# A change to a kernel

A Trainium2 kernel in Tile. Each change is traced through the code before it is run; then its result is given, and at the end why.

## The inputs

From the reference program:

~~~python
D_MODEL = 1024
BATCH = 1
SEQ = 512
DEPTH = 1
ATTN_HEADS = 8
ATTN_KV_HEADS = 2
ATTN_HEAD_DIM = 128
IDX_HEADS = 4
IDX_HEAD_DIM = 64
TOPK_MAX = 256
Q_BLOCK = 128
ROPE_THETA = 500000.0
ROPE_FRACTION = 4
SSD_EXPAND = 2
SSD_D_INNER = SSD_EXPAND * D_MODEL
SSD_HEAD_DIM = 64
SSD_HEADS = SSD_D_INNER // SSD_HEAD_DIM
SSD_GROUPS = 4
SSD_STATE = 128
SSD_CONV = 4
SSD_CHUNK = 128
SSD_CONV_CH = SSD_D_INNER + 2 * SSD_GROUPS * SSD_STATE
MEM_LEN = 256
MEM_HEADS = 4
MEM_HEAD_DIM = D_MODEL // MEM_HEADS
PEER_HEADS = 8
PEER_N_KEYS = 128
PEER_N_EXPERTS = PEER_N_KEYS * PEER_N_KEYS
PEER_KEY_DIM = 128
PEER_TOPK = 16
PEER_TOKEN_BLOCK = 128
N_BRANCHES = 2
EPS = 1e-6
IN_SPLIT_SIZES = (
    ATTN_HEADS * ATTN_HEAD_DIM,
    ATTN_KV_HEADS * ATTN_HEAD_DIM,
    ATTN_KV_HEADS * ATTN_HEAD_DIM,
    IDX_HEADS * IDX_HEAD_DIM,
    IDX_HEAD_DIM,
    IDX_HEADS,
    SSD_D_INNER,
    SSD_CONV_CH,
    SSD_HEADS,
    N_BRANCHES * D_MODEL,
)
DEPTH_2 = 2
DIFF_HEADS = 4
def setup_inputs(seed=0):
    out = dict(first_inputs(seed))
    for name, value in second_inputs(seed + 1).items():
        if name != "x":
            out[name + "_2"] = value
    for name, value in third_inputs(seed + 2).items():
        if name != "x":
            out[name + "_3"] = value
    return out
def setup_inputs(seed=0):
    import zlib
    import numpy as np
    out = dict(_drawn_inputs(seed))
    spreads = {}
    factors = {}
    for name, (base, spread) in spreads.items():
        noise = np.random.default_rng([zlib.crc32(name.encode()), seed]).standard_normal(out[name].shape)
        drawn = base * np.exp(spread * noise) if base else spread * noise
        out[name] = __import__('jax').numpy.asarray(drawn.astype(out[name].dtype))
    for name, factor in factors.items():
        out[name] = (out[name] * factor).astype(out[name].dtype)
    return out
~~~

## The kernel

This version passes the check below. Parts that the changes do not touch are left out, as marked.

~~~python
import math
from contextlib import ExitStack, contextmanager
import numpy as np
import concourse.bass as bass
import concourse.tile as tile
from concourse import mybir
F32 = mybir.dt.float32
F32R = mybir.dt.float32r
BF16 = mybir.dt.bfloat16
I32 = mybir.dt.int32
U32 = mybir.dt.uint32
AF = mybir.ActivationFunctionType
ALU = mybir.AluOpType
AX = mybir.AxisListType
PSUM = bass.MemoryType.PSUM
DRAM = bass.MemoryType.DRAM
NEG = -1.0e30
T = 512
NT = 4
D = 1024
def make_consts():
# ... lines 22 to 27 left out
    out["c_sq"] = np.stack([ident, triu, negm], axis=1).reshape(128, 384)
# ... lines 29 to 56 left out
    out["c_d12"] = np.concatenate([d1, d2], axis=1).astype(f)
    out["c_iota"] = np.broadcast_to(np.arange(128, dtype=f)[None], (128, 128)).astype(f)
# ... lines 59 to 67 left out
def pack(I):
# ... lines 69 to 73 left out
    for n in ("norm_mix_g", "norm_cross_g", "norm_mem_g", "norm_ffn_g", "dt_bias", "a_log", "d_skip", "ssd_norm_g"):
# ... lines 75 to 78 left out
    g["w_idx"] = tpack(np.concatenate([w[:, 1536:1860], w[:, 6980:7012]], axis=1), 356)
# ... lines 80 to 83 left out
    for q in range(4):
        cols += list(range(q * 512, q * 512 + 512)) + list(range(2048 + q * 128, 2048 + q * 128 + 128))
        cols += list(range(2560 + q * 128, 2560 + q * 128 + 128))
    cols = np.array(cols)
    g["w_xbc"] = fpack(xbc[:, cols])
    cw = np.concatenate([a["conv_w"][0][:, 0, :], a["conv_b"]], axis=0)[:, cols]
# ... lines 90 to 92 left out
    ws = a["w_ssd_branch"][0].reshape(4, 512, 1024)
    g["w_ssd_branch"] = np.stack([
        fpack(ws[q]).reshape(4, 2, 128, 4, 128).transpose(0, 2, 1, 3, 4) for q in range(4)])
    g["w_out"] = tpack(a["w_out"][0], 512)
    g["w_cross_q"] = fpack(a["w_cross_q"][0])
    g["w_cross_k"] = fpack(a["w_cross_kv"][0][:, :1024])
    g["w_cross_v"] = tpack(a["w_cross_kv"][0][:, 1024:], 512)
    g["w_cross_out"] = tpack(a["w_cross_out"][0], 512)
# ... lines 101 to 106 stand in the diff
    g["w_even_f"] = fpack(np.concatenate([w[:, :1024], w[:, 1536:]], axis=1))
    g["w_even_v"] = tpack(w[:, 1024:1536], 512)
    g["diff_lambda"] = a["diff_lambda_2"][0].reshape(1, 256)
    g["diff_subln_g"] = a["diff_subln_g_2"]
    g["conv_w_2"] = a["conv_w_2"][0].reshape(3, 4, 128).transpose(2, 1, 0)
    g["w_out_even"] = tpack(a["w_out_even_2"][0], 512)
    g["w_odd"] = tpack(a["w_in_odd_2"][0], 512)
# ... lines 114 to 130 left out
    g["mla_norm"] = np.concatenate([a["mla_q_norm_3"], a["mla_kv_norm_3"]], axis=1)
# ... lines 132 to 140 left out
    for n in ("mla", "dil", "mem"):
        g[f"w_br_{n}"] = fpack(a[f"w_br_{n}_3"][0]).reshape(4, 2, 128, 4, 128).transpose(0, 2, 1, 3, 4)
    g["w_o"] = tpack(a["w_o_3"][0], 512)
    g["ln3"] = np.concatenate([a[f"ln{i}_{s}_3"] for i in (1, 2, 3) for s in ("g", "b")], axis=0)
    g.update(make_consts())
    return {k: np.ascontiguousarray(v) for k, v in g.items()}
class Build:
# ... lines 148 to 154 stand in the diff
        self.wsp = p("wsplit", 5)
# ... lines 156 to 161 stand in the diff
        self.ident, self.triu, self.negm = sq[:, 0], sq[:, 1], sq[:, 2]
        self.mhalf = self.const.tile([128, 16], F32, name="mhalf")
        nc.vector.memset(self.mhalf, -0.5)
    @contextmanager
    def pools(self, **kw):
        with ExitStack() as st:
            ps = {}
            for name, spec in kw.items():
                bufs, side = spec if isinstance(spec, tuple) else (spec, None)
                k = {"side": side} if side else {}
# ... lines 172 to 180 stand in the diff
        return (pool.tile(shape, F32R, name=tag + "h", tag=tag + "h"),
                pool.tile(shape, F32R, name=tag + "l", tag=tag + "l"))
    def split(self, h, l, src):
        self.nc.scalar.activation(h, src, AF.Copy)
        self.nc.vector.tensor_sub(l, src, h.bitcast(F32))
    def wload(self, src, k, n):
        raw = self.raw.tile([128, 1024], F32, name="wr", tag="wr")
        rv = raw[:, :k * n].rearrange("p (k n) -> p k n", k=k)
        self.nc.sync.dma_start(rv, src)
        h, l = self.pair(self.wsp, [128, 1024], "w")
        self.split(h[:, :k * n], l[:, :k * n], raw[:, :k * n])
        return (h[:, :k * n].rearrange("p (k n) -> p k n", k=k),
                l[:, :k * n].rearrange("p (k n) -> p k n", k=k))
    def mm3(self, ps, a, b, start, stop):
        mm = self.nc.tensor.matmul
        mm(ps, a[0], b[0], start=start, stop=False)
        mm(ps, a[0], b[1], start=False, stop=False)
# ... lines 198 to 209 stand in the diff
        for i in blocks:
            ws = [self.wload(wd[i, j], 2, nw) for j in range(kt // 2)]
            for t in tts:
                ps = self.psum()
                for k in range(kt):
                    w = ws[k // 2]
                    c = slice(t * 128, t * 128 + 128)
                    self.mm3(ps[:, :nw], (x[0][:, xk + k, c], x[1][:, xk + k, c]),
                             (w[0][:, k % 2], w[1][:, k % 2]), k == 0, k == kt - 1)
                evac(i, t, ps[:, :nw])
                yield
    def lin_f(self, *a, **k):
        for _ in self.g_lin_f(*a, **k):
            pass
    def lin_t(self, *a, **k):
        for _ in self.g_lin_t(*a, **k):
            pass
    def weave(self, main, fill, per):
        due = 0.0
        for _ in main:
            due += per
            while due >= 1.0:
                due -= 1.0
                next(fill, None)
        for _ in fill:
            pass
    def bcast(self, pool, src, n, tag, eng=None):
        t = pool.tile([128, n], F32, name=tag, tag=tag)
        (eng or self.nc.sync).dma_start(t, src[0].partition_broadcast(128))
        return t
    def xa(self):
        return self.pair(self.xap, [128, 8, 512], "xa")
    def dtile(self, shape, dt=F32):
        self.n_dram += 1
        return self.dram.tile(shape, dt, name=f"scratch{self.n_dram}")
    def transposes(self, srcs, rows=128):
        ps = self.psum("pt")
        for i, s in enumerate(srcs):
            self.nc.tensor.transpose(ps[:rows, i * 128:(i + 1) * 128], s, self.ident)
        return ps[:rows, :len(srcs) * 128]
    def rstd(self, ss, n, eps, w=1):
        r = self.sm(w, f"rstd{w}")
        self.nc.gpsimd.tensor_scalar(r, ss, 1.0 / n, eps, op0=ALU.mult, op1=ALU.add)
        self.nc.gpsimd.tensor_tensor(r, r, self.mhalf[:, :w], op=ALU.pow)
        return r
    def sumsq(self, pool, src, n, out=None):
        j = pool.tile([128, n], BF16, name="junk", tag="junk")
        ss = self.sm(1, "ss") if out is None else out
        self.nc.scalar.activation(j, src, AF.Square, accum_out=ss)
        return ss
    def to_f(self, src, dst, t, nk=8, k0=0):
        for h in range(0, nk, 4):
            m = min(4, nk - h)
            ps = self.transposes([src[:, (h + i) * 128:(h + i + 1) * 128] for i in range(m)])
# ... lines 264 to 273 stand in the diff
        r = self.rstd(self.sumsq(pool, f, D), D, eps)
        y = pool.tile([128, D], F32, name="xn", tag="xn")
        self.nc.vector.scalar_tensor_tensor(y, f, r, g, op0=ALU.mult, op1=ALU.mult)
        self.nc.vector.tensor_add(x[:, t], x[:, t], y)
    def layer_norm(self, src, dst, g, b, eps=1e-5):
        nc = self.nc
# ... lines 280 to 284 left out
        r = self.rstd(mv[:, 1:2], 1, eps)
        nc.vector.scalar_tensor_tensor(dst, src, mv[:, 0:1], g, op0=ALU.subtract, op1=ALU.mult)
        nc.vector.scalar_tensor_tensor(dst, dst, r, b, op0=ALU.mult, op1=ALU.add)
    def softmax(self, p, lg, scale, normalize=True):
        nc = self.nc
        m, s, r = self.sm(1, "smm"), self.sm(1, "sms"), self.sm(1, "smr")
        nc.vector.tensor_reduce(m, lg, axis=AX.X, op=ALU.max)
        nc.vector.tensor_scalar(m, m, -scale, None, op0=ALU.mult)
        nc.scalar.activation(p, lg, AF.Exp, bias=m, scale=scale, accum_out=s)
        nc.vector.reciprocal(r, s)
        if normalize:
            nc.vector.tensor_scalar(p, p, r, None, op0=ALU.mult)
        return s, r
    def rope(self, pool, v, nh, half, cos, sin, tag):
# ... lines 299 to 302 left out
        for d, (u, w) in zip(ts, ((x1, c), (x2, s), (x2, c), (x1, s))):
            nc.vector.tensor_tensor(d, u, w, op=ALU.mult)
        nc.vector.tensor_sub(x1, ts[0], ts[1])
        nc.vector.tensor_add(x2, ts[2], ts[3])
    def ffn(self, x, name, evac):
        nc, A = self.nc, self.A
        g, u, d = A["ffn_g" + name], A["ffn_u" + name], A["ffn_d" + name]
        with self.pools(ffp=2, fft=3) as (fp, ft):
            for lo in range(0, 22, 4):
                n = min(4, 22 - lo)
                f = self.pair(fp, [128, 4, 512], "f")
                for i in range(n):
                    sg = ft.tile([128, 512], F32, name="sg")
                    pr = ft.tile([128, 512], F32, name="pr")
                    self.lin_f(x, 8, g, [lo + i], lambda _, ps: nc.scalar.activation(sg, ps, AF.Silu))
                    self.lin_f(x, 8, u, [lo + i], lambda _, ps: nc.vector.tensor_mul(pr, sg, ps))
                    self.split(f[0][:, i], f[1][:, i], pr)
                for h in range(2):
                    ws = [self.wload(d[h, lo // 2 + j], 2, 512) for j in range(n // 2)]
                    for t in range(NT):
                        ps = self.psum()
                        c = slice(t * 128, t * 128 + 128)
                        for k in range(n):
                            w = ws[k // 2]
                            self.mm3(ps, (f[0][:, k, c], f[1][:, k, c]), (w[0][:, k % 2], w[1][:, k % 2]),
                                     k == 0, k == n - 1)
                        evac(t, h, lo == 0, ps)
    def t5_tiles(self, pool):
        nc, A = self.nc, self.A
        out = []
        with self.pools(t5=2) as tp:
# ... lines 334 to 339 left out
            for h in range(4):
                ps = self.psum()
# ... lines 342 to 344 left out
                d = self.dtile([128 * 384])
# ... lines 346 to 348 left out
                out.append(b)
# ... lines 350 to 352 left out
    def diff_mix(self, x, mix, bias, c31):
        nc, A = self.nc, self.A
        with self.pools(da=1, dw=1, dq=2, ds=6, dt=3) as (da, dw, dq, ds, dtp):
            dl = self.bcast(dw, A["diff_lambda"], 256, "dl")
# ... lines 357 to 360 left out
            nc.vector.tensor_reduce(lam2, pr, axis=AX.X, op=ALU.add)
# ... lines 362 to 365 left out
            nc.vector.tensor_scalar(nlam, nlam, -linit, None, op0=ALU.add)
            gs = self.bcast(da, A["diff_subln_g"], 128, "subln")
            nc.vector.tensor_scalar(gs, gs, 1.0 - linit, None, op0=ALU.mult)
# ... lines 369 to 373 left out
            def heads(h):
                q, k = self.pair(dq, [128, 512], "dq"), self.pair(dq, [128, 512], "dk")
                qk[h] = q, k
                yield from self.g_lin_f(x, 8, w, [h], lambda _, ps: self.split(q[0], q[1], ps))
                yield from self.g_lin_f(x, 8, w, [4 + h], lambda _, ps: self.split(k[0], k[1], ps))
            def gated_conv(i):
                z = dw.tile([128, 512], F32, name="gcz")
                y = dw.tile([128, 512], F32, name="gcy")
                yield from self.g_lin_f(x, 8, w, [12 + i], lambda _, ps: nc.scalar.activation(z, ps, AF.Copy))
                yield from self.g_lin_f(x, 8, w, [16 + i], lambda _, ps: nc.vector.tensor_mul(z, z, ps))
                nc.vector.tensor_scalar(y, z, cw[:, i, 2:3], None, op0=ALU.mult)
                for s in (1, 2):
                    nc.vector.scalar_tensor_tensor(y[:, s:], z[:, :512 - s], cw[:, i, 2 - s:3 - s], y[:, s:],
                                                   op0=ALU.mult, op1=ALU.add)
                yield from self.g_lin_f(x, 8, w, [8 + i], lambda _, ps: nc.vector.tensor_mul(y, y, ps))
                self.split(mix[0][:, 4 + i], mix[1][:, 4 + i], y)
            def attention(h):
                q, k = qk.pop(h)
                a = dq.tile([128, 4, 128], F32, name="ao")
                for qb in range(NT):
                    n = (qb + 1) * 128
                    c = slice(qb * 128, n)
                    ps = []
                    for m in range(2):
                        r = slice(64 * m, 64 * m + 64)
                        l = self.psum("pa")
                        w1 = max(n, 256)
                        self.mm3(l[:, :w1], (q[0][r, c], q[1][r, c]), (k[0][r, :w1], k[1][r, :w1]), True, True)
                        lg = ds.tile([128, 512], F32, name="lg")
                        w0 = max(0, n - 256)
                        if w0:
                            nc.vector.tensor_scalar(lg[:, :w0], l[:, :w0], 0.125, c31[:, h:h + 1], op0=ALU.mult, op1=ALU.add)
                        nc.vector.scalar_tensor_tensor(lg[:, w0:n], l[:, w0:n], 0.125, bias[h][:, 256 - (n - w0):],
                                                       op0=ALU.mult, op1=ALU.add)
                        ps.append((lg, self.softmax(lg[:, :n], lg[:, :n], 1.0, normalize=False)))
                    (p0, (s0, r0)), (p1, (_, r1)) = ps
                    nc.vector.scalar_tensor_tensor(r1, s0, nlam, r1, op0=ALU.mult, op1=ALU.mult)
                    nc.vector.scalar_tensor_tensor(p0[:, :n], p1[:, :n], r1, p0[:, :n], op0=ALU.mult, op1=ALU.add)
                    pt = dtp.tile([128, 512], F32, name="dpt")
                    nc.scalar.activation(pt[:, :n], self.transposes([p0[:, s * 128:s * 128 + 128] for s in range(qb + 1)]), AF.Copy)
                    o = self.psum("po")
                    for s in range(qb + 1):
                        sc, hc = slice(s * 128, s * 128 + 128), slice(h * 128, h * 128 + 128)
                        self.mm1(o[:, :128], pt[:, sc], v[:, s, hc], s == 0, s == qb)
                    nc.scalar.activation(a[:, qb], o[:, :128], AF.Copy, scale=r0)
                    yield
# ... lines 420 to 422 left out
                nc.vector.tensor_reduce(ss, sq, axis=AX.X, op=ALU.add)
# ... lines 424 to 426 left out
                self.split(mix[0][:, h], mix[1][:, h], self.transposes([a[:, t] for t in range(NT)]))
            self.lin_t(x, 8, A["w_even_v"], [0], 512, lambda _, t, ps: nc.scalar.activation(v[:, t], ps, AF.Copy))
            for _ in heads(0):
                pass
            def fill():
                for h in range(4):
                    if h < 3:
                        yield from heads(h + 1)
                    yield from gated_conv(h)
            def main():
                for h in range(4):
                    yield from attention(h)
            self.weave(main(), fill(), 1.34)
    def second_block(self, x):
        nc, A = self.nc, self.A
# ... lines 442 to 445 left out
        for layer in range(2):
# ... lines 447 to 450 left out
            xa = self.xa()
# ... lines 452 to 457 left out
            with self.pools(mixp=1) as mp:
# ... lines 459 to 465 left out
                with self.pools(nrm=2, ng=1) as (nrm, ng):
                    g = self.bcast(ng, g2[4 * layer + 1:4 * layer + 2], D, "g")
                    f = ng.tile([128, 4, D], F32, name="f")
                    def evac(i, t, ps):
# ... lines 470 to 474 left out
            xa = self.xa()
            with self.pools(accp=1) as ap:
# ... lines 477 to 479 left out
                acc = ap.tile([128, 4, D], F32, name="acc")
                def evac(t, h, first, ps):
# ... lines 482 to 491 left out
    def sgu_mix(self, x):
        nc, A = self.nc, self.A
        with self.pools(sg=1, sw=2) as (sg, sw):
# ... lines 495 to 506 left out
            def ev(i, t, ps):
                nc.scalar.activation(v[:, t, (i - 2) * 512:(i - 1) * 512], ps, AF.Gelu)
                if i == 3:
                    self.layer_norm(v[:, t], v[:, t], lg, lb)
                    self.split(vp[0][:, t], vp[1][:, t], v[:, t])
# ... lines 512 to 516 left out
            for g in range(8):
                c = slice(g * 128, g * 128 + 128)
                ps = self.psum()
                pv = ps.rearrange("p (n c) -> p n c", n=4)
# ... lines 521 to 542 left out
    def g_gates(self, x, pool, wd, tiles, gd):
        def ev(i, ps):
            o = pool.tile([128, 512], F32, name="fo")
            self.nc.scalar.activation(o, ps, AF.Sigmoid)
            self.nc.sync.dma_start(gd[i], o)
        yield from self.g_lin_f(x, 8, wd, tiles, ev)
    def dilated(self, x, out, gates):
        nc, A = self.nc, self.A
        sc = 128.0 ** -0.5
        with self.pools(dc=1, dq=2, dl=3) as (dc, dq, dl):
# ... lines 553 to 568 left out
            def attention(h):
                q0, k0, q12, k12, v = qkv.pop(h)
                slope = 2.0 ** (-8.0 * (h + 1) / 12.0)
                for r in range(NT):
# ... lines 573 to 581 left out
                    pt = dl.tile([128, 768], F32, name="pt3")
# ... lines 583 to 594 left out
    def mla(self, x, out, fill):
        nc, A = self.nc, self.A
        with self.pools(ma=1, mb=2) as (ma, mb), ExitStack() as st:
# ... lines 598 to 603 left out
            with self.pools(mc=1, md=2) as (mc, md):
                g = self.bcast(mc, A["mla_norm"], 512, "mlag")
                ct = mc.tile([128, 4, 544], F32, name="ct")
                def ev(i, t, ps):
                    nc.scalar.activation(ct[:, t, i * 272:(i + 1) * 272], ps, AF.Copy)
                    if i == 0:
                        return
                    y = md.tile([128, 512], F32, name="cn")
                    for b in range(2):
                        c = slice(256 * b, 256 * b + 256)
                        r = self.rstd(self.sumsq(md, ct[:, t, c], 256), 256, 1e-5)
                        nc.vector.scalar_tensor_tensor(y[:, c], ct[:, t, c], r, g[:, c], op0=ALU.mult, op1=ALU.mult)
                    self.to_f(y, cf, t, nk=4)
                    nc.vector.tensor_copy(kr[:, t], ct[:, t, 512:544])
                    self.rope(mb, kr[:, t:t + 1], 1, 16, cs[:, 0, t], cs[:, 1, t], "rk")
# ... lines 619 to 621 left out
            def main():
                for hb in range(2):
# ... lines 624 to 629 left out
                    def evk(i, t, ps):
                        pv = ps.rearrange("p (h e) -> p h e", h=4)
# ... lines 632 to 636 left out
                    for h in range(4):
# ... lines 638 to 642 left out
                        qt, kt = qk
                        for t in range(NT):
# ... lines 645 to 648 left out
                            _, r = self.softmax(p, ps, sc, normalize=False)
                            pt = mp.tile([128, 512], F32, name="mpt")
# ... lines 651 to 660 left out
    def mem_side(self, pool, src, wk, nk, wv, nv, g=None):
        nc = self.nc
        kt = self.pair(pool, [128, nk, 256], "memk")
        v = self.pair(pool, [128, 2, 512 * nv], "memv")
        with self.pools(msa=1, msb=2) as (ma, mb):
# ... lines 666 to 679 left out
    def mem_attention(self, q, kt, v, out, heads, tiles, scale):
        nc = self.nc
        with self.pools(pta=2, ptb=6) as (pa, pb):
            for h in range(heads):
                pt = self.pair(pa, [128, 2, 512], "mempt")
# ... lines 685 to 702 left out
    def third_block(self, x):
        nc, A = self.nc, self.A
        alpha = 2.0 ** 0.25
        def half_ffn(name):
            xa = self.xa()
# ... lines 708 to 710 left out
            def evac(t, h, first, ps):
# ... lines 712 to 721 left out
        xa = self.xa()
# ... lines 723 to 727 left out
        gd, md = self.dtile([24, 128, T]), self.dtile([2, 8, 128, T])
        wg = A["w_gates3"]
        with self.pools(fl3=4) as fl, ExitStack() as rst:
            def keep(b):
# ... lines 732 to 737 left out
            with self.pools(bro=1) as bo:
# ... lines 739 to 741 left out
                with self.pools(mm=1) as mp:
                    kt, v = self.mem_side(mp, A["mem_3"], A["w_mem_k"], 4, A["w_mem_v"], 1)
# ... lines 744 to 756 left out
            with norm(1) as ln:
                def evac(i, t, ps):
# ... lines 759 to 769 left out
        nc, A = self.nc, self.A
# ... lines 771 to 801 left out
    def dsa(self, x, ad):
        nc, A = self.nc, self.A
        sc = 128.0 ** -0.5
        with self.pools(sa=1, sb=2, sd=4) as (sa, sb, sd):
# ... lines 806 to 811 left out
            def ev(i, t, ps):
                if i < 2:
                    nc.scalar.activation(qk[:, t, i * 512:(i + 1) * 512], ps, AF.Copy)
                    self.rope(sa, qk[:, t, i * 512:(i + 1) * 512].rearrange("p (h e) -> p h e", e=128), 4, 16,
                              cos[:, t, :16], sin[:, t, :16], "rq")
                    return
                nc.scalar.activation(qk[:, t, 1024:], ps[:, :256], AF.Copy)
                nc.scalar.activation(v[:, t], ps[:, 256:], AF.Copy)
                self.rope(sa, qk[:, t, 1024:].rearrange("p (h e) -> p h e", e=128), 2, 16,
                          cos[:, t, :16], sin[:, t, :16], "rk")
# ... lines 822 to 865 left out
            kt = self.pair(sa, [128, 2, 512], "kt")
# ... lines 867 to 869 left out
            for qb in range(NT):
                n = (qb + 1) * 128
                for g in range(2):
# ... lines 873 to 878 left out
                    for j in range(4):
# ... lines 880 to 885 left out
                        pt = sd.tile([128, 512], F32, name="spt")
# ... lines 887 to 894 left out
    def mix_inputs(self, x, pool, xbcd, zd):
        nc, A = self.nc, self.A
        cv = pool.tile([128, 24, 5], F32, name="convw", bufs=1)
        nc.sync.dma_start(cv, A["conv"])
        def store(f, d):
            def ev(*a):
                o = pool.tile([128, 512], F32, name="fo")
                nc.scalar.activation(o, a[-1], f)
                nc.sync.dma_start(d(*a[:-1]), o)
# ... lines 904 to 930 left out
    def ssd(self, acc, xbcd, zd, scale):
        nc, A = self.nc, self.A
        with self.pools(ea=1, eb=2) as (ea, eb):
# ... lines 934 to 950 left out
            at = ea.tile([32, 512], F32, name="acst")
            nc.vector.tensor_copy(at, self.transposes([acs[:, c] for c in range(4)], 32))
            ad = self.dtile([32, 512])
            nc.sync.dma_start(ad, at)
# ... lines 955 to 957 left out
            def prepare(g, c):
                h8, cc = slice(g * 8, g * 8 + 8), slice(c * 128, c * 128 + 128)
# ... lines 960 to 972 left out
                ps = self.psum("pa")
# ... lines 974 to 986 left out
                if c < 3:
# ... lines 988 to 994 left out
                    ps = self.psum("pa")
# ... lines 996 to 1004 left out
            for n, (g, c) in enumerate(steps):
                if n < 15:
                    prepare(*steps[n + 1])
                cf, z, xt, dec, xd, y, sc, cd = ready.pop((g, c))
                h8, cc = slice(g * 8, g * 8 + 8), slice(c * 128, c * 128 + 128)
                if c == 0:
                    ng = self.bcast(ea, A["ssd_norm_g"][:, g * 512:(g + 1) * 512], 512, "ssdg")
                    yp = self.pair(ea, [128, 4, 512], "yp")
                yd = self.psum("po")
# ... lines 1014 to 1016 left out
                if c:
                    yo = self.psum("pa")
# ... lines 1019 to 1030 left out
                nc.gpsimd.tensor_mul(yv, yv, ng)
                self.to_f(yv, yp, c, nk=4)
                yield
                if c < 3:
                    continue
                for i in range(0, 8, 2):
                    w = self.wload(A["w_ssd_branch"][g, i // 2].rearrange("p a k n -> p (a k) n"), 8, 128)
                    for j in range(2):
                        ps = self.psum()
                        for k in range(4):
                            self.mm3(ps, (w[0][:, 4 * j + k], w[1][:, 4 * j + k]), (yp[0][:, k], yp[1][:, k]), k == 0, k == 3)
                        if g == 0:
                            nc.vector.tensor_copy(acc[:, i + j], ps)
                        else:
                            nc.vector.tensor_add(acc[:, i + j], acc[:, i + j], ps)
            s4 = self.sm(4, "ss4")
            nc.vector.tensor_reduce(s4, ssq, axis=AX.X, op=ALU.add)
            nc.vector.tensor_copy(scale, self.rstd(s4, 2048, 1e-6, 4))
    def first_mix(self):
        nc, A = self.nc, self.A
        xa = self.xa()
        with self.pools(nrm=2, ng=1) as (nrm, ng):
            g = self.bcast(ng, A["norm_mix_g"], D, "g")
            xi = ng.tile([128, 4, D], F32, name="xi")
            for t in range(NT):
                nc.sync.dma_start(xi[:, t], A["x"][t * 128:t * 128 + 128])
            self.rms_f(nrm, xi, g, xa)
        xbcd, zd, gd = self.dtile([24, 128, T]), self.dtile([4, 4, 128, 512]), self.dtile([16, 128, T])
        ad = self.dtile([8, 128, T])
        with ExitStack() as lst:
            dp, fl = lst.enter_context(self.pools(dtp=1, fl=4))
            self.dtr = dp.tile([128, 4, 32], F32, name="dtr")
            rs = dp.tile([128, 4], F32, name="rs")
            self.weave(self.dsa(xa, ad), self.mix_inputs(xa, fl, xbcd, zd), 40 / 46)
            acc = lst.enter_context(self.pools(acc1=1)).tile([128, 8, 512], F32, name="acc1")
            self.weave(self.ssd(acc, xbcd, zd, rs), self.g_gates(xa, fl, A["w_gates"], range(16), gd), 1.0)
            rd = self.dtile([T])
            nc.sync.dma_start(rd.rearrange("(c p) -> p c", p=128), rs)
            rb, mpool = lst.enter_context(self.pools(g2=1, mp1=1))
            rb = rb.tile([128, T], F32, name="rb")
            nc.sync.dma_start(rb, rd.partition_broadcast(128))
            at = self.xa()
            for k in range(8):
                r = fl.tile([128, 512], F32, name="fo")
                nc.sync.dma_start(r, ad[k])
                self.split(at[0][:, k], at[1][:, k], r)
            mp = self.pair(mpool, [128, 8, 512], "mp1")
            def ev(i, ps):
                s, u = (fl.tile([128, 512], F32, name="fo") for _ in range(2))
                nc.sync.dma_start(s, gd[8 + i])
                nc.sync.dma_start(u, gd[i])
                nc.gpsimd.tensor_mul(s, s, rb)
                nc.gpsimd.tensor_mul(s, s, acc[:, i])
                nc.vector.tensor_mul(u, u, ps)
                nc.vector.tensor_add(s, s, u)
                self.split(mp[0][:, i], mp[1][:, i], s)
            self.lin_f(at, 8, A["w_attn_branch"], range(8), ev)
            x = self.ctx.enter_context(self.pools(xp=(1, "right"))).tile([128, 4, D], F32, name="x")
            for t in range(NT):
# ... lines 1090 to 1092 left out
    def open_x(self):
        return self.ctx.enter_context(self.pools(xp=1)).tile([128, 4, D], F32, name="x")
    def residual(self, x):
        def evac(i, t, ps):
            o = x[:, t, i * 512:(i + 1) * 512]
            self.nc.vector.tensor_add(o, o, ps)
        return evac
    def cross(self, x):
        nc, A = self.nc, self.A
        with self.pools(cr=1) as cr:
            kt, v = self.mem_side(cr, A["mem"], A["w_cross_k"], 8, A["w_cross_v"], 2, A["norm_mem_g"])
            xa = self.xa()
            with self.pools(nrm=2, ng=1) as (nrm, ng):
                g = self.bcast(ng, A["norm_cross_g"], D, "g")
                self.rms_f(nrm, x, g, xa)
            q = self.pair(cr, [128, 8, 512], "cq")
            self.lin_f(xa, 8, A["w_cross_q"], range(8), lambda i, ps: self.split(q[0][:, i], q[1][:, i], ps))
            out = self.xa()
            for _ in self.mem_attention(q, kt, v, out, 4, 2, 256.0 ** -0.5):
                pass
# ... lines 1113 to 1168 stand in the diff
            keys = pool.tile([128, 8, 128], F32, name="keys")
            nc.sync.dma_start(keys, A["keys"][half])
            for j in range(8):
                i = 8 * half + j
                q = pool.tile([128, T], F32, name="pq")
                self.lin_f(x, 8, A["w_peer_q"], [i], lambda _, ps: nc.scalar.activation(q, ps, AF.Copy))
                ps = self.psum("pa")
                for t in range(NT):
                    c = slice(t * 128, t * 128 + 128)
                    self.mm1(ps[:, c], q[:, c], keys[:, j])
                s = pool.tile([128, NT, 128], F32, name="psc")
                nc.scalar.activation(s, ps.rearrange("p (t k) -> p t k", t=NT), AF.Copy)
                for t in range(NT):
                    self.top16(s[:, t], vals[:, t, i], idx[:, t, i])
    def top16(self, s, vals, idx):
        nc = self.nc
        nc.vector.max(vals[:, :8], s)
        nc.vector.max_index(idx[:, :8], vals[:, :8], s)
# ... lines 1187 to 1193 stand in the diff
            for t in range(NT):
                sc = pa.tile([128, 8, 16], F32, name="sc")
                ci = pa.tile([128, 8, 16], U32, name="ci")
                for h in range(8):
                    cand = pb.tile([128, 16, 16], F32, name="cand")
                    nc.vector.tensor_tensor(cand, vals[:, t, 2 * h, :, None].to_broadcast([128, 16, 16]),
                                            vals[:, t, 2 * h + 1, None, :].to_broadcast([128, 16, 16]), op=ALU.add)
                    self.top16(cand.rearrange("p a b -> p (a b)"), sc[:, h], ci[:, h])
                    yield
                g = pa.tile([128, 8, 16], F32, name="g")
# ... lines 1204 to 1206 left out
                nc.vector.tensor_reduce(s8, g, axis=AX.X, op=ALU.add)
                nc.vector.reciprocal(s8, s8)
                nc.vector.tensor_mul(g, g, s8[:, :, None].to_broadcast([128, 8, 16]))
                es = []
                ib = pa.tile([128, 16, 16], BF16, name="ib")
                nc.vector.tensor_copy(ib, idx[:, t])
                ibv = ib.rearrange("p (h two) i -> p h two i", two=2)
                for k in range(2):
                    pi = pa.tile([128, 8, 16], U32, name="pi")
                    nc.vector.tensor_scalar(pi, ci, *((4, None) if k == 0 else (15, None)),
                                            op0=ALU.logical_shift_right if k == 0 else ALU.bitwise_and)
                    pf = pa.tile([128, 8, 16], BF16, name="pf")
                    nc.vector.tensor_copy(pf, pi)
                    yield
                    e = pa.tile([128, 128], F32, name=f"e{k}")
                    for q in range(2):
                        hs = slice(4 * q, 4 * q + 4)
                        oh = pa.tile([128, 4, 16, 16], BF16, name="oh")
                        nc.vector.tensor_tensor(oh.rearrange("p h a b -> p (h a) b"),
                                                pf[:, hs].rearrange("p h a -> p (h a)")[:, :, None].to_broadcast([128, 64, 16]),
                                                io16[:, None, :].to_broadcast([128, 64, 16]), op=ALU.is_equal)
                        yield
                        for h in range(4):
                            nc.vector.tensor_tensor(oh[:, h], oh[:, h], ibv[:, 4 * q + h, k, None, :].to_broadcast([128, 16, 16]), op=ALU.mult)
# ... lines 1231 to 1238 stand in the diff
                for i in range(3):
                    nc.vector.tensor_copy(gwp[i][:, c], rem)
# ... lines 1241 to 1247 stand in the diff
                        oa = pb.tile([128, 4, 128], BF16, name="oa")
                        ob = pb.tile([128, 4, 128], BF16, name="ob")
                        for o, k in ((oa, 0), (ob, 1)):
                            nc.vector.tensor_tensor(o, iob[:, None, :].to_broadcast([128, 4, 128]),
                                                    eab[:, k, tok, None].to_broadcast([128, 4, 128]), op=ALU.is_equal)
                        ps = self.psum("pa")
                        obs = []
                        for i in range(3):
                            og = pb.tile([128, 4, 128], BF16, name=f"og{i}")
                            nc.gpsimd.tensor_tensor(og, ob, gwp[i][:, tok, None].to_broadcast([128, 4, 128]), op=ALU.mult)
                            obs.append(og)
# ... lines 1259 to 1262 left out
                        yield
                    nc.sync.dma_start(gd[u], gs)
    def first_block(self):
        nc, A = self.nc, self.A
# ... lines 1267 to 1269 left out
        with self.pools(nrm=2, ng=1) as (nrm, ng):
            g = self.bcast(ng, A["norm_final_g"], D, "g")
            for t in range(NT):
                r = self.rstd(self.sumsq(nrm, x[:, t], D), D, 1e-6)
                nc.vector.scalar_tensor_tensor(x[:, t], x[:, t], r, g, op0=ALU.mult, op1=ALU.mult)
        return x
def body(tc, A, out, stages=(1, 2, 3)):
    with ExitStack() as ctx:
        b = Build(tc, A, out, ctx)
        if 1 in stages:
            x = b.first_block()
        else:
            x = b.open_x()
            for t in range(NT):
# ... lines 1284 to 1288 left out
        else:
            v = out.rearrange("(c p) d -> p c d", p=128) if stages == (1,) else out.rearrange("(p c) d -> p c d", c=4)
            for t in range(NT):
                tc.nc.sync.dma_start(v[:, t], x[:, t])
def kernel(**inputs):
# ... lines 1294 to 1298 left out
    aps = {n: nc.dram_tensor(n, a.shape, mybir.dt.from_np(a.dtype), kind="ExternalInput").ap() for n, a in arrays.items()}
    out = nc.dram_tensor("out", (T, D), F32, kind="ExternalOutput").ap()
# ... lines 1301 to 1303 left out
    return r.results[0]["out"].reshape(1, T, D)
~~~

## The check

Each version is built for the chip and then run in the instruction-level simulator with its race detector on. The run must end, and the outputs must be finite and agree with the reference within bounds. A version can fail by a data race, a semaphore race, a deadlock, NaN or inf, wrong values, a read of memory that it has not written, or a refusal by the build. The simulator fills memory that was never written with NaN and refuses most reads of bytes that still belong to an earlier tile. Tile gives a tile its slot at its first write; tiles of one tag take their slots in the order in which the code first writes them, while other ready work may be reordered; a deadlock over slots is found when the kernel is built.

## Change 1, to the kernel above

~~~diff
--- before.py
+++ after.py
@@ -101,6 +101,7 @@
     g["w_peer_q"] = fpack(a["w_peer_q"][0])
     g["keys"] = a["peer_sub_keys"][0].reshape(2, 8, 128, 128).transpose(0, 3, 1, 2)
     g["peer_u"] = a["peer_u"][0].reshape(128, 128, 8, 128).transpose(0, 3, 2, 1)
+    g["peer_ur"] = a["peer_u"][0]
     g["peer_v"] = a["peer_v"][0].reshape(128, 128, 1024)
     g["rel_bias"] = a["rel_bias_2"]
     w = a["w_in_even_2"][0]
@@ -148,7 +149,6 @@
     def __init__(self, tc, A, out, ctx):
         self.tc, self.nc, self.A, self.out, self.ctx = tc, tc.nc, A, out, ctx
         p = lambda name, bufs, **k: ctx.enter_context(tc.tile_pool(name=name, bufs=bufs, **k))
-        self.ps_pool = p("ps", 8, space=PSUM)
         self.dram = p("dram", 1, space=DRAM)
         self.const = p("const", 1)
         self.raw = p("wraw", 3)
@@ -156,6 +156,8 @@
         self.small = p("small", 8)
         self.xap = p("xap", 1)
         self.n_dram = 0
+        self.ps_open = ctx.enter_context(ExitStack())
+        self.banks(pl=3, pa=2, po=1, pt=2)
         nc = self.nc
         sq = self.const.tile([128, 3, 128], F32, name="c_sq")
         nc.sync.dma_start(sq, A["c_sq"].rearrange("p (a b) -> p a b", a=3))
@@ -172,9 +174,13 @@
                 ps[name] = st.enter_context(
                     self.tc.tile_pool(name=name, bufs=bufs, reuse_waits="tile", **k))
             yield [ps[n] for n in kw] if len(ps) > 1 else ps[next(iter(kw))]
-    BANKS = {"pl": 3, "pa": 2, "po": 1, "pt": 2}
+    def banks(self, **kinds):
+        self.ps_open.close()
+        self.kinds = kinds
+        self.ps_pool = self.ps_open.enter_context(
+            self.tc.tile_pool(name="ps", bufs=8, space=PSUM, reuse_waits="tile"))
     def psum(self, kind="pl"):
-        return self.ps_pool.tile([128, 512], F32, name=kind, tag=kind, bufs=self.BANKS[kind])
+        return self.ps_pool.tile([128, 512], F32, name=kind, tag=kind, bufs=self.kinds[kind])
     def sm(self, n, tag, dt=F32):
         return self.small.tile([128, n], dt, name=tag, tag=tag)
     def pair(self, pool, shape, tag):
@@ -198,12 +204,13 @@
         mm(ps, a[1], b[0], start=False, stop=stop)
     def mm1(self, ps, a, b, start=True, stop=True):
         self.nc.tensor.matmul(ps, a, b, start=start, stop=stop)
-    def g_lin_f(self, x, kt, wd, tiles, evac, n=512):
+    def g_lin_f(self, x, kt, wd, tiles, evac, n=512, c0=0):
+        c = slice(c0, c0 + n)
         for i in tiles:
             w = self.wload(wd[i], kt, 128)
             ps = self.psum()
             for k in range(kt):
-                self.mm3(ps[:, :n], (w[0][:, k], w[1][:, k]), (x[0][:, k, :n], x[1][:, k, :n]), k == 0, k == kt - 1)
+                self.mm3(ps[:, :n], (w[0][:, k], w[1][:, k]), (x[0][:, k, c], x[1][:, k, c]), k == 0, k == kt - 1)
             evac(i, ps[:, :n])
             yield
     def g_lin_t(self, x, kt, wd, blocks, nw, evac, tts=range(NT), xk=0):
@@ -264,10 +271,10 @@
             pv = ps.rearrange("p (k t) -> p k t", k=m)
             c = slice(t * 128, t * 128 + 128)
             self.split(dst[0][:, k0 + h:k0 + h + m, c], dst[1][:, k0 + h:k0 + h + m, c], pv)
-    def rms_f(self, pool, x, g, dst, eps=1e-6, tiles=range(NT)):
+    def rms_f(self, pool, x, g, dst, eps=1e-6, tiles=range(NT), keep={}):
         for t in tiles:
             r = self.rstd(self.sumsq(pool, x[:, t], D), D, eps)
-            y = pool.tile([128, D], F32, name="xn", tag="xn")
+            y = keep[t] if t in keep else pool.tile([128, D], F32, name="xn", tag="xn")
             self.nc.vector.scalar_tensor_tensor(y, x[:, t], r, g, op0=ALU.mult, op1=ALU.mult)
             self.to_f(y, dst, t)
     def post_rms(self, pool, f, g, x, t, eps=1e-6):
@@ -1113,56 +1120,114 @@
             self.lin_t(out, 8, A["w_cross_out"], [0, 1], 512, self.residual(x))
     def peer(self, x):
         nc, A = self.nc, self.A
-        xa = self.xa()
-        with self.pools(nrm=2, ng=1) as (nrm, ng):
-            g = self.bcast(ng, A["norm_ffn_g"], D, "g")
-            self.rms_f(nrm, x, g, xa)
-        act = self.dtile([128, 128, T])
-        gd = self.dtile([16, 128, 128, 32])
-        with self.pools(pk=1) as pk:
-            eab = pk.tile([128, 2, T], BF16, name="eab")
-            gw = pk.tile([128, T], F32, name="gwt")
-            gwp = [pk.tile([128, T], BF16, name=f"gwp{i}") for i in range(3)]
-            iob = pk.tile([128, 128], BF16, name="iob")
-            vals = pk.tile([128, NT, 16, 16], F32, name="vals")
-            idx = pk.tile([128, NT, 16, 16], U32, name="idx")
-            with self.pools(uo=3, tk=2) as (uo, tk):
-                iof = tk.tile([128, 128], F32, name="iof")
-                nc.sync.dma_start(iof, A["c_iota"])
-                nc.vector.tensor_copy(iob, iof)
-                self.peer_scores(xa, vals, idx, tk)
-                fill = self.peer_select(vals, idx, eab, gw, gwp, iob, gd)
-                for e in range(128):
-                    def ev(_, ps):
-                        o = uo.tile([128, T], F32, name="uo")
-                        nc.scalar.activation(o, ps, AF.Gelu)
-                        nc.sync.dma_start(act[e], o)
-                    self.lin_f(xa, 8, A["peer_u"], [e], ev)
-                    for _ in range(2):
-                        next(fill, None)
-                for _ in fill:
+        n = T - 128
+        split = 76
+        act = self.dtile([split, 128, n])
+        gd = self.dtile([12, 128, 128, 32])
+        with self.pools(ps=1, gt=4, gj=2) as (sp, gp, gj):
+            xa = self.xa()
+            xr = sp.tile([128, D], F32, name="xr")
+            with self.pools(nrm=2, ng=1) as (nrm, ng):
+                g = self.bcast(ng, A["norm_ffn_g"], D, "g")
+                self.rms_f(nrm, x, g, xa, keep={0: xr})
+            sel = {k: sp.tile([128, 128], d, name=f"sel_{k}") for k, d in (("g", F32), ("e", I32), ("d", F32))}
+            def row(table, k):
+                r = gp.tile([128, D], F32, name="row")
+                nc.gpsimd.indirect_dma_start(
+                    out=r, out_offset=None, in_=table,
+                    in_offset=bass.IndirectOffsetOnAxis(ap=sel["e"][:, k:k + 1], axis=0))
+                return r
+            def gathered(ahead=3):
+                w = sel["d"]
+                for table in (A["peer_ur"], A["peer_v"].rearrange("a b d -> (a b) d")):
+                    rows = [row(table, k) for k in range(ahead)]
+                    for k in range(128):
+                        if k + ahead < 128:
+                            rows.append(row(table, k + ahead))
+                        r = rows.pop(0)
+                        if table is A["peer_ur"]:
+                            j = gj.tile([128, D], BF16, name="gjunk")
+                            nc.vector.scalar_tensor_tensor(j, r, 1.0, xr, op0=ALU.mult, op1=ALU.mult,
+                                                           accum_out=w[:, k:k + 1])
+                        else:
+                            nc.vector.scalar_tensor_tensor(x[:, 0], r, w[:, k:k + 1], x[:, 0], op0=ALU.mult, op1=ALU.add)
+                        yield
+                    if table is A["peer_ur"]:
+                        nc.scalar.activation(w, w, AF.Gelu)
+                        nc.vector.tensor_mul(w, w, sel["g"])
+            sparse = gathered()
+            due = [0.0]
+            def step(gen, rate):
+                due[0] += rate
+                while due[0] >= 1.0:
+                    due[0] -= 1.0
+                    next(gen, None)
+            with self.pools(pk=1) as pk:
+                eab = pk.tile([128, 2, n], BF16, name="eab")
+                gw = pk.tile([128, n], F32, name="gwt")
+                gwp = [pk.tile([128, n], BF16, name=f"gwp{i}") for i in range(3)]
+                iob = pk.tile([128, 128], BF16, name="iob")
+                vals = pk.tile([128, NT, 16, 16], F32, name="vals")
+                idx = pk.tile([128, NT, 16, 16], U32, name="idx")
+                with self.pools(tk=2) as tk:
+                    iof = tk.tile([128, 128], F32, name="iof")
+                    nc.sync.dma_start(iof, A["c_iota"])
+                    nc.vector.tensor_copy(iob, iof)
+                    self.peer_scores(xa, vals, idx, tk)
+                with self.pools(uo=3) as uo:
+                    fill = self.peer_select(vals, idx, eab, gw, gwp, iob, gd, sel)
+                    for e in range(split):
+                        def ev(_, ps):
+                            o = uo.tile([128, n], F32, name="uo")
+                            nc.scalar.activation(o, ps, AF.Gelu)
+                            nc.sync.dma_start(act[e], o)
+                        self.lin_f(xa, 8, A["peer_u"], [e], ev, n=n, c0=128)
+                        for _ in range(self.RF):
+                            next(fill, None)
+                        if e >= self.E0:
+                            step(sparse, self.RA)
+                    for _ in fill:
+                        pass
+            self.banks(pl=2, pv=6)
+            acc = [self.psum("pv") for _ in range(6)]
+            order = list(range(split, 128)) + list(range(split))
+            with self.pools(vg=2, va=2, vw=4) as (vg, va, vw):
+                gts, ats, ws = {}, {}, {}
+                def first(e):
+                    if e % 4 == 0:
+                        gts[e // 4] = gt = vg.tile([128, 12, 4, 32], F32, name="gt")
+                        nc.sync.dma_start(gt, gd[:, :, e:e + 4].rearrange("c b a t -> b c a t"))
+                        ats[e // 4] = at = va.tile([128, 4, n], F32, name="at")
+                        if e < split:
+                            nc.sync.dma_start(at, act[e:e + 4].rearrange("a b t -> b a t"))
+                    a, gt = ats[e // 4][:, e % 4], gts[e // 4][:, :, e % 4]
+                    if e >= split:
+                        self.lin_f(xa, 8, A["peer_u"], [e], lambda _, ps: nc.scalar.activation(a, ps, AF.Gelu), n=n, c0=128)
+                    av = a.rearrange("p (c t) -> p c t", t=32)
+                    nc.gpsimd.tensor_mul(av, av, gt)
+                    ws[e] = w = self.pair(vw, [128, n], "pw")
+                    self.split(w[0], w[1], a)
+                def second(i, e):
+                    w = ws.pop(e)
+                    v = self.wload(A["peer_v"][e][:, None, :], 1, 1024)
+                    for t in range(3):
+                        for h in range(2):
+                            c, hc = slice(t * 128, t * 128 + 128), slice(h * 512, h * 512 + 512)
+                            self.mm3(acc[2 * t + h], (w[0][:, c], w[1][:, c]), (v[0][:, 0, hc], v[1][:, 0, hc]), i == 0, i == 127)
+                for i in range(128 + 2):
+                    if i < 128:
+                        first(order[i])
+                    if i >= 2:
+                        second(i - 2, order[i - 2])
+                    step(sparse, self.RB if i < 128 - split else self.RC)
+                for _ in sparse:
                     pass
-        with self.pools(vg=2, va=2, vw=2) as (vg, va, vw):
-            for a in range(0, 128, 4):
-                gt = vg.tile([128, 16, 4, 32], F32, name="gt")
-                nc.sync.dma_start(gt, gd[:, :, a:a + 4].rearrange("c b a t -> b c a t"))
-                at = va.tile([128, 4, T], F32, name="at")
-                nc.sync.dma_start(at, act[a:a + 4].rearrange("a b t -> b a t"))
-                w = self.pair(vw, [128, 4, T], "pw")
-                vs = []
-                for i in range(4):
-                    nc.vector.tensor_mul(at[:, i].rearrange("p (c t) -> p c t", t=32),
-                                         at[:, i].rearrange("p (c t) -> p c t", t=32), gt[:, :, i])
-                    self.split(w[0][:, i], w[1][:, i], at[:, i])
-                    vs.append(self.wload(A["peer_v"][a + i][:, None, :], 1, 1024))
-                for t in range(NT):
-                    for h in range(2):
-                        ps = self.psum()
-                        for i in range(4):
-                            c, hc = slice(t * 128, t * 128 + 128), slice(h * 512, h * 512 + 512)
-                            self.mm3(ps, (w[0][:, i, c], w[1][:, i, c]), (vs[i][0][:, 0, hc], vs[i][1][:, 0, hc]), i == 0, i == 3)
-                        o = x[:, t, h * 512:h * 512 + 512]
-                        nc.vector.tensor_add(o, o, ps)
+            for t in range(3):
+                for h in range(2):
+                    o = x[:, t + 1, h * 512:h * 512 + 512]
+                    nc.vector.tensor_add(o, o, acc[2 * t + h])
+        self.banks(pl=3, pa=2, po=1, pt=2)
+    RF, E0, RA, RB, RC = 2, 8, 1.0, 1.9, 1.2
     def peer_scores(self, x, vals, idx, pool):
         nc, A = self.nc, self.A
         for half in range(2):
@@ -1187,7 +1252,7 @@
         nc.vector.match_replace(out=s, in_to_replace=vals[:, :8], in_values=s, imm_value=-3.0e38)
         nc.vector.max(vals[:, 8:], s)
         nc.vector.max_index(idx[:, 8:], vals[:, 8:], s)
-    def peer_select(self, vals, idx, eab, gw, gwp, iob, gd):
+    def peer_select(self, vals, idx, eab, gw, gwp, iob, gd, sel):
         nc = self.nc
         with self.pools(pa=1, pb=2, pg=2) as (pa, pb, pg):
             io16 = iob[:, :16]
@@ -1231,8 +1296,13 @@
                         nc.vector.tensor_reduce(e[:, 64 * q:64 * q + 64], oh.rearrange("p h a b -> p (h a) b"), axis=AX.X, op=ALU.add)
                         yield
                     es.append(e)
+                if t == 0:
+                    nc.vector.tensor_copy(sel["g"], g.rearrange("p h s -> p (h s)"))
+                    nc.vector.scalar_tensor_tensor(es[0], es[0], 128.0, es[1], op0=ALU.mult, op1=ALU.add)
+                    nc.vector.tensor_copy(sel["e"], es[0])
+                    continue
                 tr = self.transposes([es[0], es[1], g.rearrange("p h s -> p (h s)")])
-                c = slice(t * 128, t * 128 + 128)
+                c = slice(t * 128 - 128, t * 128)
                 nc.vector.tensor_copy(eab[:, :, c], tr[:, :256].rearrange("p (k t) -> p k t", k=2))
                 rem = gw[:, c]
                 nc.vector.tensor_copy(rem, tr[:, 256:384])
@@ -1241,7 +1311,7 @@
                     if i < 2:
                         nc.vector.tensor_sub(rem, rem, gwp[i][:, c])
                 yield
-                for u in range(4 * t, 4 * t + 4):
+                for u in range(4 * t - 4, 4 * t):
                     gs = pg.tile([128, 128, 32], F32, name="gs")
                     for v in range(0, 32, 4):
                         tok = slice(32 * u + v, 32 * u + v + 4)
~~~

### Trace

1. The diff, hunk by hunk.
 - `pack` adds `g["peer_ur"] = a["peer_u"][0]`, an untransposed DRAM input.
 - `__init__` drops the fixed PSUM pool; `banks()` opens it inside `ps_open`, and `psum` takes its buffer counts from `self.kinds`.
 - `g_lin_f` gets `c0`, a column offset into `x`.
 - `rms_f` gets `keep`, which supplies an existing tile for `y`.
 - `peer` is rewritten: tokens 128 to 511 stay dense (`n = 384`), and token tile 0 goes through row gathers indexed by `sel["e"]`. Experts 76 to 127 are computed in the second loop. Six `pv` banks hold the accumulators.
 - `RF, E0, RA, RB, RC = 2, 8, 1.0, 1.9, 1.2` set how far each generator is advanced.
 - `peer_select` gets `sel`. For `t == 0` it writes `sel["g"]` and `sel["e"]` and continues; the other tiles shift their columns by 128 and their `gd` rows by 4.

2. `peer_ur` and its readers. `arrays` becomes DRAM inputs by name, and `A["peer_ur"]` is that array's handle. The dense layout `reshape(128, 128, 8, 128)` of the same tensor implies 16384 rows of 1024, so one index per partition selects a 1024-wide row, which fits `row` of [128, 1024]. The value table is `peer_v` with its first two axes merged, also 16384 by 1024. Both tables match in shape.

3. PSUM counts. At start: 3 + 2 + 1 + 2 = 8 banks. In the second phase: `pl=2, pv=6`, again 8. A [128, 512] F32 tile is 2048 bytes per partition, one bank. The six accumulators are allocated at once and never exceed six. Within each, the group starts at `i == 0` and stops at `i == 127`; the Trainium skill's PSUM page says a start clears the bits of the whole bank, and each accumulator owns its bank, so interleaving six groups clears nothing foreign. While `pv` is open, the `lin_f` calls use only `pl`. `gathered` uses no PSUM. After the last read, `banks` restores the old kinds. `reuse_waits="tile"` is the option already passed for the nested pools. Nothing is lost here.

4. `c0` and `keep`. With `n=384, c0=128` the slice is 128:512 of a 512-wide operand, so output column 0 is token 128. Other callers keep `c0=0`, so their slice stays 0:n. `keep={0: xr}` makes tile 0's normalised rows land in `xr`, written by `scalar_tensor_tensor` before `to_f`; the mutable default is never modified. Both close.

5. Shifted columns in `peer_select`. For t = 1, `c` is 0:128 and u runs 0 to 3; for t = 3, `c` is 256:384 and u runs 8 to 11. `eab`, `gw` and `gwp` are 384 wide and `gd` has 12 rows. Token slice `32*u + v` reaches 32*11 + 28 + 4 = 384. All fits and every row is written before the `gt` loads, since `for _ in fill` drains first.

6. Second loop. `order` is 76..127, then 0..75. 76 % 4 = 0, so a `gt` and `at` are fetched at each group's first expert in both halves. For e >= 76, `at` is not loaded but each slice `a` is written by the Gelu activation before `gpsimd.tensor_mul` reads it. For e < 76, `act[e:e+4]` has 76 rows; the last group is 72:76. The `pw` pair lags by two, so at most three are live out of four slots. Trip i = 2 runs `second(0, 76)`; i = 129 runs `second(127, 75)`. Closed.

7. Does `gathered` read `sel["e"]` only after it is written? The reader is `rows = [row(table, k) for k in range(ahead)]`, at the generator's first `next`. That first `next` comes from `if e >= self.E0: step(sparse, self.RA)`. At e = 8, `due[0]` goes 0.0 to 1.0, the loop condition `>= 1.0` holds, and `next(gen, None)` runs. So three gathers are traced at e = 8, reading `sel["e"][:, 0:1]`, `1:2`, `2:3`.

8. Where the writer stands by then. Each e advances `fill` by `RF` = 2, before the `step`. Through e = 8 that is 9 trips, or 18 calls of `next`.
 Yields of `peer_select` for t = 0:
 - the `for h in range(8)` loop with `self.top16(...)` then `yield`: 8;
 - for each of two k: one `yield` after `nc.vector.tensor_copy(pf, pi)`, then for each of two q one after the `is_equal` and one after `tensor_reduce(e[:, 64 * q:64 * q + 64], ...)`: 1 + 2 * 2 = 5, so 10.
 The total is 18.
 Call 1 stops at yield 1; call 16 (e = 7) stops at yield 16; call 18 (e = 8) stops at yield 18, the one after the reduction for k = 1, q = 1.

9. What follows yield 18: `es.append(e)`, then `if t == 0:` with `nc.vector.tensor_copy(sel["g"], ...)`, the combination into `es[0]`, and `nc.vector.tensor_copy(sel["e"], es[0])`. These are traced on call 19, at e = 9. The three gathers at e = 8 are therefore traced before the only write of `sel["e"]`.

10. Can something still save the order? Three lines, 1204 to 1206, are left out inside the t = 0 path. A `yield` there would only delay the write further; none can make it earlier. `sel["e"]` has no other writer: it is created by `sp.tile(...)` with no memset. Tile derives dependencies from the traced order, so the later copy becomes a write after these reads, not a producer for them. The fourth gather, k = 3, is traced in the same `next` at e = 8, because `if k + ahead < 128` appends before the first `yield`. So four index columns are read unwritten. At e = 9 the order is right, calls 19 and 20 precede the step.

11. Remaining places. `sel["d"]` columns are filled by `accum_out` 0 to 127 before the Gelu reads it whole; the order holds. `sel["g"]` is read after 128 steps, long after call 19. The tail loop `for _ in sparse` drains the rest before the pools close. `gathered` updates only `x[:, 0]`, the final adds only `x[:, 1]` to `x[:, 3]`. The gather runs on the GpSimd queue, which the DMA page of the Trainium skill names for indirect DMA.

12. Forecast. The one fault found is certain on every schedule: the gathers at e = 8 use an index tile whose first write is traced one `next` later, an off-by-one between 18 calls and 18 yields. The tile has no written bytes, or even a slot, at that read, so the failure expected first is a read of never-written memory (any garbage index would be out of bounds as well). A build-time refusal of the same read is the less likely face.

Verdict before the run: it reads memory that it has not written, or goes out of bounds (chance of passing: 4 in 100).

### Result

The version read memory that it had not written, or went out of bounds.

~~~text
RuntimeError: Attempt to read data for sbuf tensor sel_e_7927 (id: 1203) accessed memory that's potentially conflicting with
  - memkh_6284 (line 187, 
~~~

## Trying a fix

Step 9 found it: the gathers traced at e = 8 precede the copy into `sel["e"]`, traced in call 19 at e = 9. `sel_e_7927` (id 1203) is that index tile. `memkh_6284`, with its line 187, is the conflicting earlier tile; the message is cut after that number.

~~~diff
--- before.py
+++ after.py
@@ -1228,5 +1228,5 @@
                     nc.vector.tensor_add(o, o, acc[2 * t + h])
         self.banks(pl=3, pa=2, po=1, pt=2)
-    RF, E0, RA, RB, RC = 2, 8, 1.0, 1.9, 1.2
+    RF, E0, RA, RB, RC = 2, 10, 1.0, 1.9, 1.2
     def peer_scores(self, x, vals, idx, pool):
         nc, A = self.nc, self.A
~~~

By the first step, at e = 10, `fill` has had 22 calls, while the printed yields before the copy number 18. Call 19 would do, so E0 = 9 is the bare limit; 10 also covers up to three extra yields at lines 1204 to 1206. No tile grows. Steps fall by two and `for _ in sparse` drains any rest. The remaining risk is a second fault in gathers, slots or values, hidden until now. Chance of passing: 87 in 100.

The patched version passed the check.

The patched version passed in the simulator and was not run on a chip. The run confirms that a first step at e = 10 comes after the write. It does not show that 9 would do, which rests on the printed yields. The allowance for three extra yields is a guess at lines 1204 to 1206. The patch cures the fault and gives up two steps of overlap between `sparse` and the first loop.

## Why change 1 failed

The rule comes from the check: most reads of bytes that still belong to an earlier tile are refused, and Tile cannot make a read wait for a write traced later. Before the change nothing gathered by these indices, and `for _ in fill` drained `peer_select` before its results were loaded.

A chip would be harmed (not run): four columns of leftover bits would serve as row numbers. The Trainium skill's page on debugging hangs lists DMAs to invalid addresses as a cause of aborts; in-range indices would fetch wrong rows.

The trace in hindsight. The forecast was right. Step 8 decided it, with 18 calls against 18 yields; both counts recompute. Step 7's "three gathers" and step 9's "The three gathers at e = 8" are false: the first `next` issues four, as step 10 says. Step 12's "never-written memory" is false as a description of the refusal: the message shows that the bytes read conflict with those of an earlier tile. Its "or even a slot" stands, because Tile gives the slot at the first write, which is traced after this read. Its "any garbage index would be out of bounds as well" is also false, since leftover bits can hold a number from 0 to 16383. Its less likely alternative, a build refusal, did not occur. Step 10 allowed for unseen `yield`s in the left-out lines; they could only delay the write, so the finding stands. The patched version settles the second phase, the bank counts and the shifted columns for the simulator only.

To carry over. When one generator fills a tile and another, advanced at its own rate, reads it, count the producer's yields up to the write and compare with the calls made before the consumer's first read of the tile. The calls must outnumber those yields, since the traced order decides which access Tile treats as first.
